# A change to a kernel

A Trainium2 kernel in Tile. Each change is traced through the code before it is run; then its result is given, and at the end why.

## The inputs

From the reference program:

~~~python
D_MODEL = 2048
BATCH = 1
SEQ = 512
DEPTH = 1
DEC_BATCH = 8
DEC_SEQ = 4
PAST_LEN = 4096
PAGE_SIZE = 128
E_CONV = D_MODEL // 2
CONV_W = 3
E_SSM = D_MODEL // 2
GROUP = 16
N_GROUPS = E_SSM // GROUP
P_STATE = 64
N_HEADS = 4
HEAD_DIM = D_MODEL // 8
E_ATTN = N_HEADS * HEAD_DIM
MEM_LEN = 256
N_BRANCH = 3
N_IN = 4 * E_CONV + 2 * E_SSM + 2 * E_ATTN + N_BRANCH * D_MODEL
EPS = 1e-6
kernel_name = "hybrid_conv_s5_memxattn_decode_step"
_drawn_inputs = setup_inputs
def setup_inputs(seed: int = 0) -> dict:
    key = jax.random.key(seed)
    ks = jax.random.split(key, 32)
    f = jnp.float32
    nrm = lambda k, shape, s: jax.random.normal(k, shape, f) * s
    lam_im0 = math.pi * jnp.arange(P_STATE, dtype=f)
    return {
        'x_prompt': nrm(ks[0], (BATCH, SEQ, D_MODEL), 1.0),
        'x_sample': nrm(ks[1], (DEC_BATCH, DEC_SEQ, D_MODEL), 1.0),
        'mem_prompt': nrm(ks[2], (BATCH, MEM_LEN, D_MODEL), 1.0),
        'cache_mem_k': nrm(ks[3], (DEPTH, DEC_BATCH, MEM_LEN, N_HEADS, HEAD_DIM), 1.0),
        'cache_mem_v': nrm(ks[4], (DEPTH, DEC_BATCH, MEM_LEN, N_HEADS, HEAD_DIM), 1.0),
        'state_conv': nrm(ks[5], (DEPTH, DEC_BATCH, CONV_W - 1, E_CONV), 0.5),
        'state_ssm_re': nrm(ks[6], (DEPTH, DEC_BATCH, N_GROUPS, P_STATE), 0.5),
        'state_ssm_im': nrm(ks[7], (DEPTH, DEC_BATCH, N_GROUPS, P_STATE), 0.5),
        'norm_g': 1.0 + nrm(ks[8], (DEPTH, D_MODEL), 0.02),
        'mem_norm_g': 1.0 + nrm(ks[9], (DEPTH, D_MODEL), 0.02),
        'w_in': nrm(ks[10], (DEPTH, D_MODEL, N_IN), D_MODEL ** -0.5),
        'conv_w': nrm(ks[11], (DEPTH, CONV_W, E_CONV), CONV_W ** -0.5),
        'w_conv_out': nrm(ks[12], (DEPTH, E_CONV, D_MODEL), E_CONV ** -0.5),
        'ssm_lambda_re': -0.5 + nrm(ks[13], (DEPTH, N_GROUPS, P_STATE), 0.01),
        'ssm_lambda_im': lam_im0 + nrm(ks[14], (DEPTH, N_GROUPS, P_STATE), 0.01),
        'ssm_log_dt': jax.random.uniform(ks[15], (DEPTH, N_GROUPS), f, math.log(1e-3), math.log(1e-1)),
        'ssm_b_re': nrm(ks[16], (DEPTH, N_GROUPS, P_STATE, GROUP), GROUP ** -0.5),
        'ssm_b_im': nrm(ks[17], (DEPTH, N_GROUPS, P_STATE, GROUP), GROUP ** -0.5),
        'ssm_c_re': nrm(ks[18], (DEPTH, N_GROUPS, GROUP, P_STATE), P_STATE ** -0.5),
        'ssm_c_im': nrm(ks[19], (DEPTH, N_GROUPS, GROUP, P_STATE), P_STATE ** -0.5),
        'ssm_d': 1.0 + nrm(ks[20], (DEPTH, E_SSM), 0.1),
        'w_glu_a': nrm(ks[21], (DEPTH, E_SSM, D_MODEL), E_SSM ** -0.5),
        'w_glu_b': nrm(ks[22], (DEPTH, E_SSM, D_MODEL), E_SSM ** -0.5),
        'w_mem_k': nrm(ks[23], (DEPTH, D_MODEL, E_ATTN), D_MODEL ** -0.5),
        'w_mem_v': nrm(ks[24], (DEPTH, D_MODEL, E_ATTN), D_MODEL ** -0.5),
        'w_attn_out': nrm(ks[25], (DEPTH, E_ATTN, D_MODEL), E_ATTN ** -0.5),
        'w_out': nrm(ks[26], (DEPTH, D_MODEL, D_MODEL), D_MODEL ** -0.5),
        'final_norm_g': 1.0 + nrm(ks[27], (D_MODEL,), 0.02),
    }
def setup_inputs(seed=0):
    import zlib
    import numpy as np
    out = dict(_drawn_inputs(seed))
    spreads = {}
    factors = {'mem_norm_g': 7.656, 'ssm_lambda_re': 16.311, 'ssm_d': 5.037, 'final_norm_g': 7.97}
    for name, (base, spread) in spreads.items():
        noise = np.random.default_rng([zlib.crc32(name.encode()), seed]).standard_normal(out[name].shape)
        drawn = base * np.exp(spread * noise) if base else spread * noise
        out[name] = __import__('jax').numpy.asarray(drawn.astype(out[name].dtype))
    for name, factor in factors.items():
        out[name] = (out[name] * factor).astype(out[name].dtype)
    return out
~~~

## The kernel

This version passes the check below. Parts that the changes do not touch are left out, as marked.

~~~python
from contextlib import ExitStack
import concourse.bass as bass
import concourse.tile as tile
from concourse import mybir
from concourse.masks import make_identity
F32 = mybir.dt.float32
F32R = mybir.dt.float32r
I32 = mybir.dt.int32
AF = mybir.ActivationFunctionType
ALU = mybir.AluOpType
AX = mybir.AxisListType
PSUM = bass.MemoryType.PSUM
DRAM = bass.MemoryType.DRAM
EPS = 1e-6
MAGIC = 12582912.0
D = 2048
E = 1024
T = 544
NH = 272
TP = 512
Q = 8
G = 64
def hybrid_step_kernel(
    tc, x_prompt, x_sample, mem_prompt, cache_mem_k, cache_mem_v, state_conv,
    state_ssm_re, state_ssm_im, norm_g, mem_norm_g, w_in, conv_w, w_conv_out,
    lam_re, lam_im, log_dt, b_re, b_im, c_re, c_im, ssm_d, w_glu_a, w_glu_b,
    w_mem_k, w_mem_v, w_attn_out, w_out, final_norm_g,
    y_prompt, y_sample, new_k, new_v, new_conv_p, new_re_p, new_im_p,
    new_conv_s, new_re_s, new_im_s,
):
    nc = tc.nc
    W_IN = w_in[0]
    V, S, P = nc.vector, nc.scalar, nc.gpsimd
    ctx = ExitStack()
    with ctx:
        const = ctx.enter_context(tc.tile_pool(name="const", bufs=1))
        small = ctx.enter_context(tc.tile_pool(name="small", bufs=6))
# ... lines 38 to 48 stand in the diff
        ys_d = dram.tile([E, T], F32, name="ys_d")
        cv_d = dram.tile([E, T], F32, name="cv_d")
        od_d = dram.tile([E, T], F32, name="od_d")
        gz_d = dram.tile([E, T], F32, name="gz_d")
        gt_d = dram.tile([3, 8, 128, 2, T], F32, name="gt_d")
        kd = dram.tile([16, G, 128], F32, name="kd")
        ident = const.tile([128, 128], F32, name="ident")
        make_identity(nc, ident)
        cw_n = const.tile([56, 128], F32, name="cw_n")
        S.dma_start(out=cw_n[0:24], in_=conv_w[0].rearrange("w (k p) -> (w k) p", p=128))
        S.dma_start(out=cw_n[24:40], in_=norm_g[0].rearrange("(k p) -> k p", p=128))
        S.dma_start(out=cw_n[40:56], in_=mem_norm_g[0].rearrange("(k p) -> k p", p=128))
        cw = const.tile([128, 56], F32, name="cw")
        warm = const.tile([128, 1], F32, name="warm")
        def sqrt_table():
            S.activation(warm, ident[:, 0:1], AF.Sqrt)
        sqrt_table()
        def auxt(name="aux"):
            return aux.tile([128, 512], F32, name=name, tag="aux")
        ct_ps = auxt()
        nc.tensor.transpose(ct_ps[:, :56], cw_n, ident[:56, :56])
        V.tensor_copy(cw, ct_ps[:, :56])
        def split(hi, lo, src):
            S.activation(hi, src, AF.Copy)
# ... lines 73 to 85 stand in the diff
        later = []
        rate = [1]
        def tick(n=None):
            if later:
                later.pop(0)()
            for _ in range(n or rate[0]):
                while bg:
                    try:
                        next(bg[0])
                        break
                    except StopIteration:
                        bg.pop(0)
        def flush():
            while later:
                later.pop(0)()
        def proj(w, col0, rh, rl, nk):
            ps = [ws["mm"].tile([128, 2, 512], F32, name="mmps") for _ in range(2)]
            for blk, hi, lo in stream(w, col0, nk):
                for m in range(2):
                    for q in range(4):
                        kt = blk * 4 + q
                        lh = hi[:, q, m * 128:(m + 1) * 128]
                        ll = lo[:, q, m * 128:(m + 1) * 128]
                        for n in range(2):
                            nc.tensor.matmul(ps[m][:, n, :NH], lh, rh(kt, n),
                                             start=(kt == 0), stop=False)
                        for n in range(2):
                            nc.tensor.matmul(ps[m][:, n, :NH], lh, rl(kt, n),
                                             start=False, stop=False)
                        for n in range(2):
                            nc.tensor.matmul(ps[m][:, n, :NH], ll, rh(kt, n),
                                             start=False, stop=(kt == nk - 1))
                tick()
            return [p[:, :, :NH] for p in ps]
        def two(ap):
            return ap.rearrange("p (n t) -> p n t", n=2)
        def norm_rows(xr, junk, rows, how="act"):
            ss = small.tile([128, 1], F32, name="ss")
            c = {"act": D, "dve": 0, "both": D // 2}[how]
            if c:
                S.activation(junk[:rows, :c], xr[:rows, :c], AF.Square, accum_out=ss[:rows])
            if c < D:
                s2 = small.tile([128, 1], F32, name="ss2") if c else ss
                V.scalar_tensor_tensor(out=junk[:rows, c:], in0=xr[:rows, c:], scalar=1.0,
                                       in1=xr[:rows, c:], op0=ALU.mult, op1=ALU.mult,
                                       accum_out=s2[:rows])
# ... lines 132 to 139 left out
        def rstd_of(ss, rows):
            m = small.tile([128, 1], F32, name="ms")
            V.tensor_scalar(m[:rows], ss[:rows], 1.0 / D, EPS, op0=ALU.mult, op1=ALU.add)
# ... lines 143 to 151 left out
        def transpose_rows(xrs, hi, lo, g0):
            n = len(xrs)
            per = 4 // n
            for kq in range(16 // per):
# ... lines 156 to 161 left out
                for k in range(per):
                    kt = kq * per + k
                    src = pt[:, k * n * 128:(k + 1) * n * 128]
                    g = cw[:, g0 + kt:g0 + kt + 1]
                    S.activation(hi[:, kt, 0:n * 128], src, AF.Copy, scale=g)
                    V.scalar_tensor_tensor(out=lo[:, kt, 0:n * 128], in0=src, scalar=g,
                                           in1=hi[:, kt, 0:n * 128].bitcast(F32),
                                           op0=ALU.mult, op1=ALU.subtract)
        xs = ExitStack()
        xpool = xs.enter_context(tc.tile_pool(name="xpool", bufs=1, side="right", reuse_waits="tile"))
        xh = xpool.tile([128, 16, T], F32R, name="xh")
        xl = xpool.tile([128, 16, T], F32R, name="xl")
# ... lines 174 to 182 left out
        with tc.tile_pool(name="prep", bufs=1, reuse_waits="tile") as prep:
            xrs = [prep.tile([128, D], F32, name=f"xr{i}") for i in range(5)]
            for i in (0, 4, 1, 2, 3):
                load_rows(xrs[i], i)
            for i, how in ((0, "both"), (4, "act"), (1, "both"), (2, "both"), (3, "both")):
                junk = prep.tile([128, D], F32, name="junk", bufs=5)
# ... lines 189 to 196 left out
            split(xh[:, :, TP:T], xl[:, :, TP:T], xd)
            transpose_rows(xrs[:4], xh, xl, 24)
        with tc.tile_pool(name="scp", bufs=1, side="right", reuse_waits="tile") as scp:
# ... lines 200 to 207 left out
        def xrh(kt, n):
            return xh[:, kt, n * NH:(n + 1) * NH]
        def xrl(kt, n):
            return xl[:, kt, n * NH:(n + 1) * NH]
        def s5_work():
            s5s = ExitStack()
            s5t = s5s.enter_context(tc.tile_pool(name="s5t", bufs=1, reuse_waits="tile"))
# ... lines 215 to 217 left out
            with tc.tile_pool(name="par", bufs=1, reuse_waits="tile") as par:
                def pt(name, shape=(G, 64), dt=F32):
                    return par.tile(list(shape), dt, name=name)
# ... lines 221 to 248 left out
                dt_, _ = exp_acc(ld, "dt", (G, 1))
# ... lines 250 to 279 left out
                for _ in range(2):
# ... lines 281 to 285 left out
                PR = pt("PR", (G, 10, 2, 64))
                yield
                PI = pt("PI", (G, 10, 2, 64))
# ... lines 289 to 317 left out
                def cmul(k, i, j):
                    ar, ai = PR[:, 8 - i, 0, :], PI[:, 8 - i, 1, :]
                    br, bi = PR[:, 8 - j, 0, :], PI[:, 8 - j, 1, :]
                    V.tensor_mul(t1, ar, br)
# ... lines 322 to 324 left out
                    V.tensor_mul(t2, ai, br)
# ... lines 326 to 333 left out
                def tab(dst, src, i0, n):
                    pp = auxt()
                    for i in range(n):
                        nc.tensor.transpose(pp[:, i * G:(i + 1) * G],
                                            src[:, i0 + i].rearrange("g r p -> g (r p)"),
# ... lines 339 to 347 left out
            s5 = s5s.enter_context(tc.tile_pool(name="s5", bufs=1, reuse_waits="tile"))
# ... lines 349 to 357 left out
            c0 = cn[0].rearrange("p (q r s) -> p q r s", r=2, s=64)
            c1 = cn[1].rearrange("p (q r s) -> p q r s", r=2, s=64)
            S.dma_start(out=c0[:, :, 0, :], in_=c_re[0].rearrange("g c p -> (g c) p").rearrange("(q r) p -> r q p", r=128))
            S.dma_start(out=c0[:, :, 1, :], in_=c_im[0].rearrange("g c p -> (g c) p").rearrange("(q r) p -> r q p", r=128))
            P.tensor_scalar(c1[:, :, 0, :], c0[:, :, 1, :], -1.0, None, op0=ALU.mult)
            P.tensor_copy(c1[:, :, 1, :], c0[:, :, 0, :])
            P.tensor_copy(c0[:, :, 1, :], c1[:, :, 0, :])
            yield
            for dst, src in ((Cx, cn[0]), (Cs, cn[1])):
                for hf in range(2):
                    pp = auxt()
                    for q in range(4):
                        nc.tensor.transpose(pp[:, q * 128:(q + 1) * 128],
                                            src[:, (hf * 4 + q) * 128:(hf * 4 + q + 1) * 128], ident)
                    V.tensor_copy(dst[:, hf * 512:(hf + 1) * 512], pp)
            bx = slot("bx")
            bs = slot("bs")
            for (o0, src) in ((0, b_re), (64, b_im)):
                S.dma_start(out=v3(bx[o0:o0 + 64]), in_=src[0].rearrange("g p c -> p g c"))
# ... lines 377 to 409 left out
            for q in range(4):
                r = slice(32 * q, 32 * q + 32)
# ... lines 412 to 452 left out
            def load_u(hf):
                gs = slice(32 * hf, 32 * hf + 32)
                for t in range(Q):
                    nc.sync.dma_start(out=U[16 * t:16 * t + 16, gs, 8:72], in_=su_v[:, gs, t * 64:(t + 1) * 64])
                    if t < 4:
                        src = su_v[:, gs, TP + t * 8:TP + t * 8 + 8]
                        nc.sync.dma_start(out=U[16 * t:16 * t + 16, gs, 0:8], in_=src)
                        nc.sync.dma_start(out=U[16 * (t + 4):16 * (t + 4) + 16, gs, 72:80], in_=src)
                    if t % 4 == 3:
                        yield
            for ct in range(8):
# ... lines 464 to 471 left out
                for hf in range(2):
                    pp = auxt()
                    for q in range(4):
                        g = hf * 4 + q
                        nc.tensor.transpose(pp[:, q * 128:(q + 1) * 128],
                                            ab[:, g * 128:(g + 1) * 128], ident)
                    S.copy(bt[:, hf * 512:(hf + 1) * 512], pp)
                for hf in range(2):
                    px = auxt()
                    for q in range(4):
                        g = hf * 4 + q
                        nc.tensor.matmul(px[:, q * 72:(q + 1) * 72], bt[:, g * 128:(g + 1) * 128],
                                         U[:, g0 + g, 8:80], start=True, stop=True)
                    gg = g0 + hf * 4
# ... lines 486 to 525 left out
            for ct in range(8):
# ... lines 527 to 534 left out
                for hf in range(2):
                    py = auxt()
                    for q in range(4):
                        g = hf * 4 + q
# ... lines 539 to 542 left out
                    gg = g0 + hf * 4
                    S.copy(U[:, gg:gg + 4, 0:72], py[:, :288].rearrange("p (g j) -> p g j", j=72))
                if ct % 4 == 3:
                    gs = slice(8 * (ct - 3), 8 * (ct + 1))
# ... lines 547 to 552 left out
            s5s.close()
            yield
        at = {}
        def mem_work():
            ats = ExitStack()
            ap1 = ats.enter_context(tc.tile_pool(name="ap1", bufs=1, reuse_waits="tile"))
            o_all = ap1.tile([128, 8, T], F32, name="o_all")
            qd = ap1.tile([128, 8, 32], F32, name="qd")
            mts = ExitStack()
            mtp = mts.enter_context(tc.tile_pool(name="mtp", bufs=1, reuse_waits="tile"))
# ... lines 563 to 565 left out
            with tc.tile_pool(name="mprep", bufs=1, reuse_waits="tile") as prep:
                mrs = []
                for i in range(2):
                    xr = prep.tile([128, D], F32, name=f"mr{i}")
                    S.dma_start(out=xr, in_=mem_prompt[0, i * 128:(i + 1) * 128, :])
                    junk = prep.tile([128, D], F32, name="mjunk")
                    norm_rows(xr, junk, 128)
                    mrs.append(xr)
                transpose_rows(mrs, mth, mtl, 40)
            at.update(ats=ats, mts=mts, o_all=o_all, qd=qd, mth=mth, mtl=mtl)
        su_done = []
        bg.append(s5_work())
        rate[0] = 2
        with tc.tile_pool(name="sup", bufs=3, side="right", reuse_waits="tile") as sup:
            for p in range(4):
                ps = proj(W_IN, 4 * E + p * 256, xrh, xrl, 16)
                for m in range(2):
                    su_t = sup.tile([128, T], F32, name="su_t")
# ... lines 584 to 586 left out
                if p % 2:
                    su_done.append(p)
        rate[0] = 1
        cvs = ExitStack()
        cvp = cvs.enter_context(tc.tile_pool(name="cvp", bufs=2, side="right", reuse_waits="tile"))
        ncT = cvp.tile([128, 8, 18], F32, name="ncT", bufs=1)
        bg.append(mem_work())
        for p in range(4):
            psc = proj(W_IN, E + p * 256, xrh, xrl, 16)
            ccs = []
            for m in range(2):
                cc = cvp.tile([128, T], F32, name="cc")
                S.copy(two(cc), psc[m])
                ccs.append(cc)
            psh = proj(W_IN, 2 * E + p * 256, xrh, xrl, 16)
            cvo = []
            for m in range(2):
# ... lines 604 to 610 left out
                cv = cvp.tile([128, T], F32, name="cv")
                cvo.append(cv)
                def taps(ct=ct, v=v, vd=vd, cv=cv):
# ... lines 614 to 619 left out
                    for src, sh, o0, n in ((v, 64, 0, TP), (vd, 8, TP, 32)):
                        dst = cv[:, o0:o0 + n]
                        V.tensor_scalar(dst, src[:, 0:n], cw[:, ct:ct + 1], None, op0=ALU.mult)
                        for w in (1, 2):
                            V.scalar_tensor_tensor(out=dst, in0=src[:, w * sh:w * sh + n],
                                                   scalar=cw[:, 8 * w + ct:8 * w + ct + 1], in1=dst,
                                                   op0=ALU.mult, op1=ALU.add)
                later.append(taps)
# ... lines 628 to 632 left out
            for m in range(2):
                ct = 2 * p + m
                sg = cvp.tile([128, T], F32, name="sg")
                S.activation(two(sg), psz[m], AF.Sigmoid)
                V.tensor_mul(two(sg), psz[m], two(sg))
                P.tensor_mul(cvo[m], cvo[m], sg)
                P.dma_start(out=cv_d[ct * 128:(ct + 1) * 128, :], in_=cvo[m])
        ncr = cvp.tile([18, E], F32, name="ncr", tag="row4", bufs=1)
        for hf in range(2):
            pp = auxt()
            for q in range(4):
                nc.tensor.transpose(pp[:18, q * 128:(q + 1) * 128], ncT[:, hf * 4 + q, :], ident)
            V.tensor_copy(ncr[:, hf * 512:(hf + 1) * 512], pp[:18, :])
        P.dma_start(out=new_conv_p[0, 0], in_=ncr[0:2])
        for r in range(2):
            P.dma_start(out=new_conv_s[0, :, r, :], in_=ncr[2 + 8 * r:10 + 8 * r])
        cvs.close()
        tick(1000)
# ... lines 651 to 659 left out
        ap2s = ExitStack()
        ap2 = ap2s.enter_context(tc.tile_pool(name="ap2", bufs=1, reuse_waits="tile"))
        def head_work(hd, qh, ql, kn, vn):
# ... lines 663 to 667 left out
            kh = ap2.tile([128, 2, 256], F32R, name="kh")
            kl = ap2.tile([128, 2, 256], F32R, name="kl")
            split(kh, kl, kT.rearrange("p (a b) -> p a b", a=2))
            vh = ap2.tile([128, 2, 256], F32R, name="vh")
            vl = ap2.tile([128, 2, 256], F32R, name="vl")
            split(vh, vl, vn)
            yield
            p_ts = []
            for lp in range(2):
                sc = auxt()
                for lt in (2 * lp, 2 * lp + 1):
                    scv = sc[:, (lt % 2) * 256:(lt % 2) * 256 + 256]
                    i = 0
                    for dt in range(2):
                        for a, b in ((qh, kh), (qh, kl), (ql, kh)):
# ... lines 683 to 687 left out
                    p_ts.append(p_t)
# ... lines 689 to 691 left out
            for mt in range(2):
# ... lines 693 to 696 left out
                split(ph[:, mt, :], pl[:, mt, :], pT)
# ... lines 698 to 708 left out
        for hd in range(4):
            ps = proj(W_IN, 6 * E + hd * 256, xrh, xrl, 16)
            qh = ap2.tile([128, 2, T], F32R, name="qh")
            ql = ap2.tile([128, 2, T], F32R, name="ql")
            for m in range(2):
                split(two(qh[:, m, :]), two(ql[:, m, :]), ps[m])
                V.tensor_copy(qd[:, hd * 2 + m, :], ps[m][:, 1, 240:272])
            kv = []
            for w, nm, dst in ((w_mem_k[0], "k", new_k), (w_mem_v[0], "v", new_v)):
                ps = ws["mm"].tile([128, 2, 512], F32, name="mmps")
                for blk, hi, lo in stream(w, hd * 256, 16):
                    for mt in range(2):
                        for q in range(4):
                            kt = blk * 4 + q
# ... lines 723 to 725 left out
                            nc.tensor.matmul(o, lh, hi[:, q, :], start=(kt == 0), stop=False)
                            nc.tensor.matmul(o, lh, lo[:, q, :], start=False, stop=False)
                            nc.tensor.matmul(o, ll, hi[:, q, :], start=False, stop=(kt == 15))
                    tick()
# ... lines 730 to 732 left out
                kv.append(nat)
            bg.append(head_work(hd, qh, ql, kv[0], kv[1]))
        def decode_work():
            ap2s.close()
            mts.close()
            with tc.tile_pool(name="ap3", bufs=1, reuse_waits="tile") as ap3:
                kbs, vbs = {}, {}
                def load(d, src, b, name):
                    if b < 8:
                        t = ap3.tile([128, 2, 1024], F32, name=name, bufs=2)
                        P.dma_start(out=t, in_=src[0, b].rearrange("(t p) h d -> p t (h d)", p=128))
# ... lines 744 to 763 left out
                for b in range(8):
# ... lines 765 to 778 left out
                    if prev is not None:
# ... lines 780 to 784 left out
                softmax_rows(sc[:, 0:256], p_t)
                yield
                pp = auxt()
                for mt in range(2):
                    nc.tensor.transpose(pp[:, mt * 128:(mt + 1) * 128], p_t[:, mt * 128:(mt + 1) * 128], ident)
                ppv = pp[:, :256].rearrange("p (t x) -> p t x", t=2)
                for b in range(8):
                    V.tensor_copy(PM[:, b, :, b::8], ppv[:, :, b::8])
                yield
                po = auxt("dpo")
                for b in range(8):
                    vb = vbs.pop(b)
                    for mt in range(2):
                        for hd in range(4):
                            nc.tensor.matmul(po[32 * hd:32 * hd + 32, 0:256], PM[:, b, mt, 32 * hd:32 * hd + 32],
                                             vb[:, mt, hd * 256:(hd + 1) * 256], start=(b == 0 and mt == 0),
                                             stop=(b == 7 and mt == 1))
                    load(vbs, cache_mem_v, b + 2, "vb")
                    if b % 2:
                        yield
                od = ap3.tile([128, 256], F32, name="od")
                V.tensor_copy(od, po[:, 0:256])
                pp = auxt()
                for dt in range(2):
                    nc.tensor.transpose(pp[:, dt * 128:(dt + 1) * 128], od[:, dt * 128:(dt + 1) * 128], ident)
                ov = o_all.rearrange("p (h t) l -> p t h l", t=2)
                V.tensor_copy(ov[:, :, :, TP:T], pp[:, :256].rearrange("p (t h l) -> p t h l", t=2, h=4))
        bg.append(decode_work())
        rate[0] = 2
        with tc.tile_pool(name="azp", bufs=2, side="right", reuse_waits="tile") as azp:
            gzd = azp.tile([128, 8, 32], F32, name="gzd", bufs=1)
            for p in range(4):
                ps = proj(W_IN, 7 * E + p * 256, xrh, xrl, 16)
                for m in range(2):
                    ct = 2 * p + m
                    gz = azp.tile([128, T], F32, name="gz")
                    S.activation(two(gz), ps[m], AF.Sigmoid)
                    V.tensor_mul(two(gz), ps[m], two(gz))
                    P.tensor_copy(gzd[:, ct, :], gz[:, TP:T])
                    P.tensor_mul(o_all[:, ct, 0:TP], o_all[:, ct, 0:TP], gz[:, 0:TP])
            tick(1000)
            V.tensor_mul(o_all[:, :, TP:T], o_all[:, :, TP:T], gzd)
        for ct in range(8):
            S.dma_start(out=od_d[ct * 128:(ct + 1) * 128, :], in_=o_all[:, ct, :])
        ats.close()
# ... lines 830 to 868 stand in the diff
                    P.tensor_mul(st, st, sg)
                    S.activation(sg, st, AF.Square)
                    V.tensor_scalar(sg, sg, 0.044715, 1.0, op0=ALU.mult, op1=ALU.add)
                    P.tensor_mul(sg, sg, st)
                    S.activation(sg, sg, AF.Sigmoid, scale=1.5957691216057308)
                    V.tensor_mul(st, st, sg)
                    S.dma_start(out=gz_d[ct * 128:(ct + 1) * 128, :], in_=st)
# ... lines 876 to 906 stand in the diff
                for k in range(8):
                    for a, t in ((hi, th), (hi, tl), (lo, th)):
                        nc.tensor.matmul(ps, a[:, k, :], t[:, k, :], start=new and i == 0, stop=i == 23,
                                         skip_group_check=not new)
                        i += 1
            s1 = ssm.tile([128, 8, 128], F32, name="sum1")
            pa = psA.tile([128, 512], F32, name="pA")[:, :NH]
            V.tensor_add(s1, a21, a22)
            product(pa, 1, a11, True)
            S.copy(o[0][:, :NH], pa)
            pb = psB.tile([128, 512], F32, name="pB")[:, :NH]
            product(pb, 5, s1, True)
            S.copy(o[1][:, NH:], pb)
            P.tensor_sub(a21, a11, a21)
            V.tensor_sub(a11, s1, a11)
            product(pa, 6, a11, False)
            S.copy(o[0][:, NH:], pa)
            V.tensor_sub(s1, a12, a11)
            product(pb, 3, s1, False)
            V.tensor_add(o[0][:, NH:], pb, o[0][:, NH:])
            product(pa, 7, a21, False)
            V.tensor_add(o[1][:, NH:], pa, o[1][:, NH:])
            pc = psB.tile([128, 512], F32, name="pB")[:, :NH]
            product(pc, 2, a12, True)
# ... lines 931 to 938 stand in the diff
                S.activation(sg[:, 0, :], sg[:, 0, :], AF.Sigmoid)
                S.activation(sg[:, 1, NH:], sg[:, 1, NH:], AF.Sigmoid)
                P.dma_start(out=gt_d[br, jp], in_=sg)
# ... lines 942 to 1004 stand in the diff
                    i = 0
                    for k in range(4):
                        for a, t in ((hi, th), (hi, tl), (lo, th)):
                            nc.tensor.matmul(ps[s], a[:, k, s * 128:(s + 1) * 128], t[:, k, :],
                                             start=new and i == 0, stop=i == 11, skip_group_check=not new)
                            i += 1
            bank = lambda pool, nm: [pool.tile([128, 512], F32, name=nm)[:, :NH] for _ in range(2)]
            t0, t1 = slice(0, NH), slice(NH, T)
            s1 = bp.tile([128, 4, 256], F32, name="bsum")
            pa = bank(pbA, "pbA")
            V.tensor_add(s1, a21, a22)
            product(pa, 1, a11, True)
            for s in range(2):
                S.copy(o[s][:, t0], pa[s])
            pb = bank(pbB, "pbB")
            product(pb, 5, s1, True)
            for s in range(2):
                S.copy(o[2 + s][:, t1], pb[s])
            P.tensor_sub(a21, a11, a21)
            V.tensor_sub(a11, s1, a11)
            product(pa, 6, a11, False)
            for s in range(2):
                S.copy(o[s][:, t1], pa[s])
            V.tensor_sub(s1, a12, a11)
            product(pb, 3, s1, False)
            for s in range(2):
                V.tensor_add(o[s][:, t1], pb[s], o[s][:, t1])
            product(pa, 7, a21, False)
            for s in range(2):
                V.tensor_add(o[2 + s][:, t1], pa[s], o[2 + s][:, t1])
            pc = bank(pbB, "pbB")
            product(pc, 2, a12, True)
            for s in range(2):
                V.tensor_add(o[s][:, t0], pc[s], o[s][:, t0])
            tick()
            product(pa, 4, a22, False)
            for s in range(2):
                S.copy(o[2 + s][:, t0], pa[s])
            tick()
# ... lines 1044 to 1050 stand in the diff
        def outs():
# ... lines 1052 to 1078 stand in the diff
            sg = gate(1, q)
            for m in range(4):
                V.tensor_mul(sg[m], o[m], sg[m])
            o = outs()
            winograd2(w_glu_b[0], q * 512, Fz, o)
            for m in range(4):
                S.activation(o[m], o[m], AF.Sigmoid)
# ... lines 1086 to 1101 stand in the diff
            return ml[kt][:, n * NH:(n + 1) * NH]
        sqrt_table()
        for i in range(5):
            load_rows(yt[i], i)
        fg = fin.tile([128, D], F32, name="fg")
        S.dma_start(out=fg, in_=final_norm_g.partition_broadcast(128))
        ssp = fin.tile([128, 5, 8], F32, name="ssp")
        wlp = ctx.enter_context(tc.tile_pool(name="wlp", bufs=4, reuse_waits="tile"))
        yp_v = y_prompt[0].rearrange("(j t) d -> t j d", t=Q)
        ys_o = y_sample.rearrange("b l d -> l b d")
        def rows_of(i):
            return 128 if i < 4 else 32
        def residual(jp, tiles, oT):
            for i in tiles:
                rows = rows_of(i)
                pp = auxt()
                for m in range(2):
                    nc.tensor.transpose(pp[:rows, m * 128:(m + 1) * 128],
                                        oT[m][:, i * 128:i * 128 + rows], ident)
                yv = yt[i][:rows, jp * 256:(jp + 1) * 256]
                V.tensor_add(yv, pp[:rows, 0:256], yv)
                sq = fin.tile([128, 256], F32, name="sq", bufs=2)
                S.activation(sq[:rows], yv, AF.Square, accum_out=ssp[:rows, i, jp:jp + 1])
                P.tensor_mul(yv, yv, fg[:rows, jp * 256:(jp + 1) * 256])
        def finish(tiles):
            for i in tiles:
                rows = rows_of(i)
                ss = small.tile([128, 1], F32, name="ss")
                V.reduce_sum(out=ss[:rows], in_=ssp[:rows, i, :], axis=AX.X)
                r = rstd_of(ss, rows)
                if i % 2:
                    S.mul(yt[i][:rows], yt[i][:rows], r[:rows, 0:1])
                else:
                    V.tensor_scalar(yt[i][:rows], yt[i][:rows], r[:rows, 0:1], None, op0=ALU.mult)
                if i < 4:
                    for s in range(2):
                        nc.sync.dma_start(out=yp_v[2 * i + s], in_=yt[i][64 * s:64 * s + 64])
                else:
                    for l in range(4):
                        S.dma_start(out=ys_o[l], in_=yt[i][8 * l:8 * l + 8])
        for jp in range(7):
            ps = proj(w_out[0], jp * 256, mrh, mrl, 16)
            oT = [fin.tile([128, T], F32, name="oT", bufs=4) for _ in range(2)]
            for m in range(2):
                S.copy(two(oT[m]), ps[m])
            residual(jp, range(5), oT)
        blocks = list(stream(w_out[0], 7 * 256, 16, wlp))
        ps = [ws["mm"].tile([128, 2, 512], F32, name="mmps") for _ in range(2)]
        oT = [fin.tile([128, T], F32, name="oT", bufs=4) for _ in range(2)]
        for n in range(2):
            for m in range(2):
                for blk, hi, lo in blocks:
                    for q in range(4):
                        kt = blk * 4 + q
                        lh = hi[:, q, m * 128:(m + 1) * 128]
                        ll = lo[:, q, m * 128:(m + 1) * 128]
                        o = ps[m][:, n, :NH]
# ... lines 1159 to 1161 left out
                (S.copy if m else V.tensor_copy)(oT[m][:, n * NH:(n + 1) * NH], ps[m][:, n, :NH])
# ... lines 1163 to 1174 left out
def kernel(**inputs):
# ... lines 1176 to 1182 left out
    for name in _INS:
        a = _np.ascontiguousarray(inputs[name])
        arrays[f"in_{name}_dram"] = a
        args.append(nc.dram_tensor(f"in_{name}_dram", a.shape, _mybir.dt.from_np(a.dtype), kind="ExternalInput").ap())
    for i, (shape, dtype) in enumerate(_OUTS):
        dt = _mybir.dt.from_np(_np.dtype(dtype))
        args.append(nc.dram_tensor(f"out_{i}_dram", shape, dt, kind="ExternalOutput").ap())
# ... lines 1190 to 1192 left out
    return tuple(r.results[0][f"out_{i}_dram"] for i in range(len(_OUTS)))
~~~

## The check

Each version is built for the chip and then run in the instruction-level simulator with its race detector on. The run must end, and the outputs must be finite and agree with the reference within bounds. A version can fail by a data race, a semaphore race, a deadlock, NaN or inf, wrong values, a read of memory that it has not written, or a refusal by the build. The simulator fills memory that was never written with NaN and refuses most reads of bytes that still belong to an earlier tile. Tile gives a tile its slot at its first write; tiles of one tag take their slots in the order in which the code first writes them, while other ready work may be reordered; a deadlock over slots is found when the kernel is built.

## Change 1, to the kernel above

~~~diff
--- before.py
+++ after.py
@@ -38,11 +38,22 @@
         dram = ctx.enter_context(tc.tile_pool(name="dram", bufs=1, space=DRAM))
         aux = ctx.enter_context(tc.tile_pool(name="aux", bufs=4, space=PSUM, side="right"))
         ws = {}
+        wraw = ctx.enter_context(tc.tile_pool(name="wraw", bufs=4, reuse_waits="tile"))
+        whl = ctx.enter_context(tc.tile_pool(name="whl", bufs=2, reuse_waits="tile"))
+        def rings(raw=(), hl=()):
+            ws.update(rawr=[wraw] * 4 + list(raw), hlr=[whl] * 2 + list(hl), nr=0, nh=0)
+        rings()
+        def raw_tile():
+            t = ws["rawr"][ws["nr"] % len(ws["rawr"])].tile([128, 1024], F32, name="raw")
+            ws["nr"] += 1
+            return t
+        def hl_tiles():
+            p = ws["hlr"][ws["nh"] % len(ws["hlr"])]
+            ws["nh"] += 1
+            return p.tile([128, 1024], F32R, name="whi"), p.tile([128, 1024], F32R, name="wlo")
         def open_std():
             st = ws["st"] = ExitStack()
             ctx.callback(st.close)
-            ws["raw"] = st.enter_context(tc.tile_pool(name="wraw", bufs=4, reuse_waits="tile"))
-            ws["hl"] = st.enter_context(tc.tile_pool(name="whl", bufs=2, reuse_waits="tile"))
             ws["mm"] = st.enter_context(tc.tile_pool(name="mm", bufs=2, space=PSUM, reuse_waits="tile"))
         open_std()
         su_d = dram.tile([E, T], F32, name="su_d")
@@ -73,13 +84,16 @@
             V.tensor_sub(lo, src, hi.bitcast(F32))
         def stream(w, col0, nk, pool=None):
             for b in range(nk // 4):
-                raw = ws["raw"].tile([128, 4, 256], F32, name="raw")
+                raw = raw_tile().rearrange("p (k n) -> p k n", k=4)
                 nc.sync.dma_start(
                     out=raw,
                     in_=w[b * 512:(b + 1) * 512, col0:col0 + 256].rearrange(
                         "(k p) n -> p k n", p=128))
-                hi = (pool or ws["hl"]).tile([128, 4, 256], F32R, name="whi")
-                lo = (pool or ws["hl"]).tile([128, 4, 256], F32R, name="wlo")
+                if pool:
+                    hi, lo = (pool.tile([128, 1024], F32R, name=n) for n in ("whi", "wlo"))
+                else:
+                    hi, lo = hl_tiles()
+                hi, lo = (t.rearrange("p (k n) -> p k n", k=4) for t in (hi, lo))
                 split(hi, lo, raw)
                 yield b, hi, lo
         bg = []
@@ -830,39 +844,53 @@
         xts = ExitStack()
         xtp = xts.enter_context(tc.tile_pool(name="xtp", bufs=1, side="right", reuse_waits="tile"))
         XT = {n: (xtp.tile([128, 8, NH], F32R, name=f"xth{n}"), xtp.tile([128, 8, NH], F32R, name=f"xtl{n}"))
-              for n in (4, 5, 6)}
+              for n in (6, 5, 4)}
         blk = lambda kh, n: tuple(x[:, 8 * kh:8 * kh + 8, n * NH:(n + 1) * NH] for x in (xh, xl))
         XT[1], XT[7], XT[2], XT[3] = blk(0, 0), blk(0, 1), blk(1, 0), blk(1, 1)
         szs = ExitStack()
-        szp = szs.enter_context(tc.tile_pool(name="szp", bufs=2, reuse_waits="tile"))
+        szf = szs.enter_context(tc.tile_pool(name="szf", bufs=2, reuse_waits="tile"))
+        szp = szs.enter_context(tc.tile_pool(name="szp", bufs=4, reuse_waits="tile"))
         def factors():
-            for c in range(4):
+            fs = []
+            def adds(c):
                 k2 = slice(2 * c, 2 * c + 2)
                 f = []
-                for n, e in ((1, P), (7, V), (3, P), (2, V)):
-                    t = szp.tile([128, 2, NH], F32, name=f"f{n}", bufs=4 if n == 7 else 2)
-                    e.tensor_add(t, XT[n][0][:, k2].bitcast(F32), XT[n][1][:, k2].bitcast(F32))
+                for n in (1, 7, 3, 2):
+                    t = (szp if n == 7 else szf).tile([128, 2, NH], F32, name=f"f{n}")
+                    P.tensor_add(t, XT[n][0][:, k2].bitcast(F32), XT[n][1][:, k2].bitcast(F32))
                     f.append(t)
-                yield
-                b11, b12, b22, b21 = f
-                V.tensor_sub(b11, b12, b11)
+                fs.append((k2, *f))
+            def subs(c):
+                k2, b11, b12, b22, b21 = fs[c]
+                P.tensor_sub(b11, b12, b11)
                 P.tensor_sub(b12, b22, b12)
-                V.tensor_sub(b22, b22, b11)
+                P.tensor_sub(b22, b22, b11)
                 P.tensor_sub(b21, b21, b22)
-                yield
                 f7.append((b12, k2))
+            def splits(c):
+                k2, b11, b12, b22, b21 = fs[c]
                 for n, t in ((5, b11), (6, b22), (4, b21)):
                     split(XT[n][0][:, k2], XT[n][1][:, k2], t)
+            for c in range(5):
+                if c < 4:
+                    adds(c)
+                    yield
+                if c:
+                    splits(c - 1)
+                    yield
+                if c < 4:
+                    subs(c)
                     yield
         f7 = []
+        rate[0] = 1
         bg.append(factors())
         for p in range(4):
             ps = proj(W_IN, 5 * E + p * 256, xrh, xrl, 16)
             for m in range(2):
                 ct = 2 * p + m
-                st = szp.tile([128, T], F32, name="stage", bufs=4)
+                st = szp.tile([128, T], F32, name="stage")
                 nc.sync.dma_start(out=st, in_=ys_d[ct * 128:(ct + 1) * 128, :])
-                sg = szp.tile([128, T], F32, name="gate", bufs=4)
+                sg = szp.tile([128, T], F32, name="gate")
                 S.activation(two(sg), ps[m], AF.Sigmoid)
                 V.tensor_mul(two(sg), ps[m], two(sg))
                 def gelu(ct=ct, st=st, sg=sg):
@@ -876,31 +904,31 @@
                 later.append(gelu)
         flush()
         tick(1000)
-        for t, k2 in f7:
-            split(XT[7][0][:, k2], XT[7][1][:, k2], t)
+        for i, (t, k2) in enumerate(f7):
+            S.activation(XT[7][0][:, k2], t, AF.Copy)
+            (P if i % 2 else V).tensor_sub(XT[7][1][:, k2], t, XT[7][0][:, k2].bitcast(F32))
         szs.close()
         ws["st"].close()
+        brs = ExitStack()
+        sgp = brs.enter_context(tc.tile_pool(name="sgp", bufs=2, reuse_waits="tile"))
+        bgp = brs.enter_context(tc.tile_pool(name="bgp", bufs=4, reuse_waits="tile"))
         sts = ExitStack()
-        srw = sts.enter_context(tc.tile_pool(name="srw", bufs=3, reuse_waits="tile"))
-        ssm = sts.enter_context(tc.tile_pool(name="ssm", bufs=2, reuse_waits="tile"))
-        shl = sts.enter_context(tc.tile_pool(name="shl", bufs=3, reuse_waits="tile"))
-        sgp = sts.enter_context(tc.tile_pool(name="sgp", bufs=3, reuse_waits="tile"))
+        srw = sts.enter_context(tc.tile_pool(name="srw", bufs=4, reuse_waits="tile"))
+        ssm = sts.enter_context(tc.tile_pool(name="ssm", bufs=1, reuse_waits="tile"))
+        shl = sts.enter_context(tc.tile_pool(name="shl", bufs=1, reuse_waits="tile"))
         psA = sts.enter_context(tc.tile_pool(name="psA", bufs=2, space=PSUM, reuse_waits="tile"))
         psB = sts.enter_context(tc.tile_pool(name="psB", bufs=1, space=PSUM, reuse_waits="tile"))
+        rings([srw] * 4, [shl])
         def winograd(w, col0, XT, o):
-            raw = []
-            for kh in range(2):
-                r = srw.tile([128, 8, 256], F32, name="sraw")
-                for hf in range(2):
-                    r0 = kh * 1024 + hf * 512
-                    nc.sync.dma_start(out=r[:, 4 * hf:4 * hf + 4],
-                                      in_=w[r0:r0 + 512, col0:col0 + 256].rearrange("(k p) n -> p k n", p=128))
-                raw.append(r)
-            a11, a21 = raw[0][:, :, 0:128], raw[0][:, :, 128:256]
-            a12, a22 = raw[1][:, :, 0:128], raw[1][:, :, 128:256]
+            blk = {}
+            for f, kh in ((0, 0), (1, 0), (1, 1), (0, 1)):
+                blk[f, kh] = raw_tile().rearrange("p (k n) -> p k n", k=8)
+                c0 = col0 + 128 * f
+                nc.sync.dma_start(out=blk[f, kh], in_=w[kh * 1024:kh * 1024 + 1024, c0:c0 + 128].rearrange(
+                    "(k p) n -> p k n", p=128))
+            a11, a12, a21, a22 = blk[0, 0], blk[0, 1], blk[1, 0], blk[1, 1]
             def product(ps, n, src, new):
-                hi = shl.tile([128, 8, 128], F32R, name="shi")
-                lo = shl.tile([128, 8, 128], F32R, name="slo")
+                hi, lo = (t.rearrange("p (k n) -> p k n", k=8) for t in hl_tiles())
                 split(hi, lo, src)
                 th, tl = XT[n]
                 i = 0
@@ -931,8 +959,20 @@
             V.tensor_add(o[0][:, :NH], pc, o[0][:, :NH])
             product(pa, 4, a22, False)
             return pa
+        bk = []
+        def load_big(src):
+            for c in range(2):
+                b = []
+                for kh in range(2):
+                    t = bgp.tile([128, 2, T], F32, name="big")
+                    r0 = (4 * kh + 2 * c) * 128
+                    nc.sync.dma_start(out=t, in_=src[r0:r0 + 256, :].rearrange("(k p) t -> p k t", p=128))
+                    b.append(t)
+                bk.append([slice(2 * c, 2 * c + 2), b[0][:, :, :NH], b[0][:, :, NH:], b[1][:, :, :NH], b[1][:, :, NH:]])
         for br in (2, 0, 1):
             for jp in range(8):
+                if (br, jp) == (2, 2):
+                    load_big(od_d)
                 sg = sgp.tile([128, 2, T], F32, name="sgate")
                 pa = winograd(W_IN, 8 * E + br * D + jp * 256, XT, (sg[:, 0, :], sg[:, 1, :]))
                 S.activation(sg[:, 1, :NH], pa, AF.Sigmoid)
@@ -942,63 +982,55 @@
         sts.close()
         xts.close()
         xs.close()
-        brs = ExitStack()
-        fcp = brs.enter_context(tc.tile_pool(name="fcp", bufs=1, side="right", reuse_waits="tile"))
         mgs = ExitStack()
         mgp = mgs.enter_context(tc.tile_pool(name="mgp", bufs=1, reuse_waits="tile"))
         mg = [mgp.tile([128, T], F32, name=f"mg{j}") for j in range(16)]
+        frs = ExitStack()
+        fcp = {}
+        for ns, nb in (((3, 7, 2, 4), 1), ((6,), 2), ((5,), 2), ((1,), 2)):
+            pool = frs.enter_context(tc.tile_pool(name=f"f{ns[0]}p", bufs=nb, side="right", reuse_waits="tile"))
+            fcp.update({n: pool for n in ns})
         bps = ExitStack()
         bp = bps.enter_context(tc.tile_pool(name="bp", bufs=1, reuse_waits="tile"))
+        bxr = bps.enter_context(tc.tile_pool(name="bxr", bufs=1, reuse_waits="tile"))
+        bxh = bps.enter_context(tc.tile_pool(name="bxh", bufs=1, reuse_waits="tile"))
         pbA = bps.enter_context(tc.tile_pool(name="pbA", bufs=2, space=PSUM, reuse_waits="tile"))
         pbB = bps.enter_context(tc.tile_pool(name="pbB", bufs=2, space=PSUM, reuse_waits="tile"))
-        def factor(F, n):
-            F[n] = tuple(fcp.tile([128, 4, NH], F32R, name=f"b{hl}{n}", bufs=2 if n in (1, 5, 6) else 1)
-                         for hl in "hl")
-            return F[n]
-        def factors_of(src, F):
-            bk = []
-            for c in range(2):
-                b = []
-                for kh in range(2):
-                    t = bp.tile([128, 2, T], F32, name="big", bufs=6)
-                    r0 = (4 * kh + 2 * c) * 128
-                    S.dma_start(out=t, in_=src[r0:r0 + 256, :].rearrange("(k p) t -> p k t", p=128))
-                    b.append(t)
-                bk.append((b[0][:, :, :NH], b[0][:, :, NH:], b[1][:, :, :NH], b[1][:, :, NH:]))
+        rings([bxr], [bxh])
+        def build(F, n, c):
+            if n not in F:
+                F[n] = tuple(fcp[n].tile([128, 4, NH], F32R, name=f"b{hl}{n}") for hl in "hl")
+            k2, b11, b12, b21, b22 = bk[c]
+            if n == 5:
+                (P if c else V).tensor_sub(b11, b12, b11)
+            elif n == 6:
+                P.tensor_sub(b12, b22, b12)
+                P.tensor_sub(b11, b22, b11)
+            elif n == 4:
+                P.tensor_sub(b21, b21, b11)
+            src = {1: b11, 5: b11, 6: b11, 3: b22, 7: b12, 2: b21, 4: b21}[n]
+            split(F[n][0][:, k2], F[n][1][:, k2], src)
+            if n == 4 and c:
+                bk.clear()
+        def early(F, src):
+            load_big(src)
             yield
             for n in (1, 5, 6):
-                factor(F, n)
-            rest = []
-            for c, (b11, b12, b21, b22) in enumerate(bk):
-                k2 = slice(2 * c, 2 * c + 2)
-                split(F[1][0][:, k2], F[1][1][:, k2], b11)
-                P.tensor_sub(b11, b12, b11)
-                yield
-                split(F[5][0][:, k2], F[5][1][:, k2], b11)
-                P.tensor_sub(b12, b22, b12)
-                yield
-                P.tensor_sub(b11, b22, b11)
-                split(F[6][0][:, k2], F[6][1][:, k2], b11)
-                yield
-                rest.append((k2, b11, b12, b21, b22))
-            F["rest"] = rest
-        def finish_factors(F):
-            for n, i in ((3, 4), (7, 2), (2, 3), (4, None)):
-                h, l = factor(F, n)
-                for r in F["rest"]:
-                    if i is None:
-                        P.tensor_sub(r[3], r[3], r[1])
-                    split(h[:, r[0]], l[:, r[0]], r[i or 3])
+                for c in range(2):
+                    build(F, n, c)
+                yield
         def winograd2(w, col0, F, o):
             blk = {}
-            for kh, mh_ in ((0, 1), (1, 1), (0, 0), (1, 0)):
-                t = blk[mh_, kh] = bp.tile([128, 4, 256], F32, name="blk", bufs=5)
+            for kh, mh_ in ((0, 0), (0, 1), (1, 1), (1, 0)):
+                t = blk[mh_, kh] = raw_tile().rearrange("p (k n) -> p k n", k=4)
                 nc.sync.dma_start(out=t, in_=w[kh * 512:kh * 512 + 512, col0 + 256 * mh_:col0 + 256 * mh_ + 256]
                                   .rearrange("(k p) n -> p k n", p=128))
             a11, a12, a21, a22 = blk[0, 0], blk[0, 1], blk[1, 0], blk[1, 1]
             def product(ps, n, src, new):
-                hi = bp.tile([128, 4, 256], F32R, name="bhi", bufs=2)
-                lo = bp.tile([128, 4, 256], F32R, name="blo", bufs=2)
+                if n not in F:
+                    for c in range(2):
+                        build(F, n, c)
+                hi, lo = (t.rearrange("p (k n) -> p k n", k=4) for t in hl_tiles())
                 split(hi, lo, src)
                 th, tl = F[n]
                 for s in range(2):
@@ -1044,7 +1076,7 @@
         def gate(br, q):
             out = []
             for i in range(2):
-                sg = bp.tile([128, 2, T], F32, name="big", bufs=6)
+                sg = sgp.tile([128, 2, T], F32, name="sgate")
                 S.dma_start(out=sg, in_=gt_d[br, 2 * q + i])
                 out += [sg[:, 0, :], sg[:, 1, :]]
             return out
@@ -1052,27 +1084,24 @@
             return [bp.tile([128, T], F32, name="bo", bufs=4) for _ in range(4)]
         rate[0] = 1
         Fa, Fc, Fz = {}, {}, {}
-        for _ in factors_of(od_d, Fa):
-            pass
-        finish_factors(Fa)
-        bg.append(factors_of(cv_d, Fc))
         for q in range(4):
             winograd2(w_attn_out[0], q * 512, Fa, mg[4 * q:4 * q + 4])
+            if not q:
+                bg.append(early(Fc, cv_d))
             sg = gate(2, q)
             for m in range(4):
                 V.tensor_mul(mg[4 * q + m], mg[4 * q + m], sg[m])
         tick(1000)
-        finish_factors(Fc)
-        bg.append(factors_of(gz_d, Fz))
         for q in range(4):
             o = outs()
             winograd2(w_conv_out[0], q * 512, Fc, o)
+            if not q:
+                bg.append(early(Fz, gz_d))
             sg = gate(0, q)
             for m in range(4):
                 V.tensor_mul(o[m], o[m], sg[m])
                 P.tensor_add(mg[4 * q + m], mg[4 * q + m], o[m])
         tick(1000)
-        finish_factors(Fz)
         for q in range(4):
             o = outs()
             winograd2(w_glu_a[0], q * 512, Fz, o)
@@ -1086,16 +1115,19 @@
                 V.tensor_mul(sg[m], sg[m], o[m])
                 P.tensor_add(mg[4 * q + m], mg[4 * q + m], sg[m])
         bps.close()
-        brs.close()
+        frs.close()
+        rings()
+        open_std()
+        ytp = ctx.enter_context(tc.tile_pool(name="ytp", bufs=1, side="right", reuse_waits="tile"))
+        yt = [ytp.tile([128, D], F32, name=f"yt{i}") for i in range(5)]
         mhp = ctx.enter_context(tc.tile_pool(name="mhp", bufs=1, side="right", reuse_waits="tile"))
         mh = [mhp.tile([128, T], F32R, name=f"mh{j}") for j in range(16)]
         ml = [mhp.tile([128, T], F32R, name=f"ml{j}") for j in range(16)]
         for j in range(16):
             split(mh[j], ml[j], mg[j])
         mgs.close()
-        open_std()
+        brs.close()
         fin = ctx.enter_context(tc.tile_pool(name="fin", bufs=1, reuse_waits="tile"))
-        yt = [fin.tile([128, D], F32, name=f"yt{i}") for i in range(5)]
         def mrh(kt, n):
             return mh[kt][:, n * NH:(n + 1) * NH]
         def mrl(kt, n):
~~~

### Trace

1. The hunks, in order.
 - Hunk 1: pools `wraw` (4 bufs) and `whl` (2) become permanent; `rings`, `raw_tile` and `hl_tiles` rotate over pools; `open_std` keeps only PSUM `mm`.
 - Hunk 2: `stream` takes flat 1024-column tiles and views them as `[128,4,256]`.
 - Hunk 3: `XT` is created in the order 6, 5, 4; new pool `szf`; `factors` is staged as adds, splits, subs; `rate[0] = 1`.
 - Hunk 4: the f7 split is divided between V and P; `sgp` and `bgp` move into `brs` on the left; `winograd` loads four `[128,8,128]` blocks.
 - Hunk 5: `load_big`, called at `(2, 2)` for `od_d`.
 - Hunk 6: `fcp` becomes four right-side pools in `frs`; `build` and `early`; `winograd2` takes blocks and hi/lo pairs from the rings.
 - Hunk 7: gates come from `sgp`. Hunk 8: factor calls are replaced by lazy builds.
 - Hunk 9: `ytp` on the right, and a new close order.

2. Rings in `stream`. `rawr` is `wraw` four times, so each call rotates in one pool, as before. A whi and a wlo of 4096 B each equal the old `[128,4,256]` size. The views are taken by `.rearrange`, and `hi.bitcast(F32)` then acts on an AP, as on the slices passed by `split(xh[:, :, TP:T], ...)`. The last `list(stream(..., wlp))` needs four live pairs, and `wlp` has bufs=4.

3. `factors`, by hand. c=0: adds(0), subs(0). c=1: adds(1), splits(0), subs(1). c=2: adds(2), splits(1), subs(2). c=4: splits(3). Does adds(2) take an `szf` slot still wanted? Slots hold c=0 and c=1; the last reader of c=0's b11, b22, b21 is splits(0), emitted before adds(2). `f7` keeps b12 for four c's, and `szp` has 4 bufs for `f7`. There are 12 steps and 16 ticks, then `tick(1000)`. The operands unpack as f1, f7, f3, f2, that is b11, b12, b22, b21, with the old arithmetic.

4. Overwrite of XT[7]. It aliases `xh`/`xl`, the proj operands. The loop `for i, (t, k2) in enumerate(f7)` is emitted after all four `proj` calls, so the recorded write-after-read edges cover it. The P form reads and writes SBUF only: fp32 `t`, bitcast hi, F32R lo. Pool is barred from PSUM, which does not enter here. The Trainium skill does not say that Pool may not emit F32R; no printed line refuses it.

5. `winograd` blocks. Old `a21` was raw[0] columns 128:256, that is kh=0, f=1; new `a21 = blk[1, 0]` with key (f, kh). `a12` is kh=1, f=0 in both. Rows are `kh*1024 + k*128 + p`, as before. Each call takes four tiles of an eight-entry ring: the first four from `wraw`, the second call from `srw`, the third from `wraw` again, waiting only on call one. hi/lo rotate over whl, whl, shl; any pair needs only the pair three products earlier to be read. `sum1` has one live tile per call, so bufs=1 orders successive calls without a cycle.

6. Space in the `winograd` phase, in bytes. Right: xh and xl 69632, xtp 6×8704 = 52224. Left: wraw 16384, whl 16384, sgp 2×4352 = 8704, bgp 4×4352 = 17408, srw 16384, ssm 4096, shl 8192. Sum: 209408. The limit is 224 KiB less the 16 KiB descriptor scratch, about 208 KiB by the Trainium skill's SBUF page. That leaves about 3,400. Visible `const` tiles are ident 512, cw_n 512, cw 224 and warm 32: 1280. The remaining bytes, about 2,100, have to hold `small` and any `const` tile in omitted lines; `small` takes six slots per tag, at 32 B a tile 192 per tag. ss, ss2 and ms are printed; the rest of the tags stand in omitted lines. The total cannot be fully closed, but no printed tile exceeds it.

7. Space in the later phases. `bp` phase: 32768 + 8704 + 17408 + mg 34816 + factors (4×8704 + 3×17408 = 87040) + bo 8704 + bsum 4096 + bxr 4096 + bxh 8192 = 205824. Handover: 32768 + 26112 + 34816 + yt 40960 + mh/ml 69632 = 204288. Both lie below the step 6 peak. PSUM: aux 4 banks, with mm 4, or psA+psB 3, or pbA+pbB 4; never more than 8.

8. Pool nesting. Left: brs (sgp, bgp), then sts, closed before mgp, then bps. Closing goes bps, mgs, brs, top first. Right: xts, xs, then frs, then ytp and mhp. `fin` opens on the left after `brs.close()`. PSUM `mm` reopens after pbA and pbB are closed.

9. `build` arithmetic. `bk` entries are (k2, b11, b12, b21, b22). Product order is 1, 5, 6, 3, 7, 2, 4. n=1 splits b11; n=5 makes b11 = b12-b11; n=6 makes b12 = b22-b12, then b11 = b22-b11. n=3 reads b22 untouched, n=7 the new b12, n=2 the old b21, n=4 b21-b11. All agree with the removed `factors_of` and `finish_factors`.

10. Does `bk` ever hold two sources? For Fa, q=0 builds all seven and n=4 with c=1 clears it; only then `bg.append(early(Fc, cv_d))`. `tick(1000)` finishes Fc's 1, 5, 6. Conv q=0 builds 3, 7, 2, 4 and clears; only then Fz is queued. The glu_b pass finds every n in F. `early` runs in ticks between products of attention, which read Fa alone by then.

11. Could slots deadlock? `fcp` for 1, 5, 6 has two buffers: Fc beside Fa, Fz into Fa's after attention. 3, 7, 2, 4 have one: Fc[3] is written at conv q=0, after attention's last read in program order. The second `load_big` waits on the four bigs, all read by q=0 of the previous stage. `gate` takes two sgate tiles of 2; their readers are emitted before the next `gate`. The ring of five in `winograd2`: q=1 takes bxr and three wraw tiles, the wraw tiles awaiting only q=0. Every wait points backward in emission order.

12. DRAM order. `od_d`, `cv_d` and `gz_d` are dram tiles written before `load_big` is emitted, and `gt_d` is stored before its gate is read; Tile derives these waits although the loads move to nc.sync.

13. No fault is found. The riskiest new access is the lazy `build` on shared `bk` tiles, closed by `bk.clear()` followed by the append of `early`. The residual risk is the margin of about 3,400 bytes in step 6, with some `small` tags unseen. The forecast is a pass.

Verdict before the run: it passes the check (chance of passing: 75 in 100).

### Result

The version passed the check.

## Why change 1 passed

A near version read memory that it had not written, or went out of bounds:

~~~text
RuntimeError: Attempt to read data for sbuf tensor bh6_17583 (id: 1487) accessed memory that's potentially conflicting with
  - xh_100 (line 186, 
~~~

From that version to this one:

~~~diff
--- before.py
+++ after.py
@@ -1005,5 +1005,5 @@
                 (P if c else V).tensor_sub(b11, b12, b11)
             elif n == 6:
-                P.tensor_sub(b12, b12, b22)
+                P.tensor_sub(b12, b22, b12)
                 P.tensor_sub(b11, b22, b11)
             elif n == 4:
@@ -1019,5 +1019,5 @@
                 for c in range(2):
                     build(F, n, c)
-                    yield
+                yield
         def winograd2(w, col0, F, o):
             blk = {}
@@ -1092,4 +1092,5 @@
             for m in range(4):
                 V.tensor_mul(mg[4 * q + m], mg[4 * q + m], sg[m])
+        tick(1000)
         for q in range(4):
             o = outs()
@@ -1101,4 +1102,5 @@
                 V.tensor_mul(o[m], o[m], sg[m])
                 P.tensor_add(mg[4 * q + m], mg[4 * q + m], o[m])
+        tick(1000)
         for q in range(4):
             o = outs()
~~~

`product` builds a factor only when it is wholly absent: `if n not in F`. `build` registers the pair as soon as its first half starts (`F[n] = tuple(...)`), so a half-built factor would count as finished. Here `early` builds both halves of a factor before its `yield`, and `tick(1000)` drains it before the next stage.

The near version yielded after each half and had neither drain. `early` is queued after q=0. The three remaining `winograd2` calls make two `tick()` each at `rate[0] = 1`: six steps. They run the load, then n=1 twice, n=5 twice, and only c=0 of n=6. `product(pa, 6, a11, False)` then finds 6 in F and reads an upper half not yet written: the seventh step falls to the first `tick()` of conv q=0, after that read. Those bytes last belonged to `xh`, whose closed space the right-side factor pools reuse; hence `bh6` against `xh_100`. The message does not name the stage; likely Fc, whose n=6 pair takes the second, fresh slot. The first differing line is a separate fault that this message does not report: `P.tensor_sub(b12, b12, b22)` gives factor 7 the opposite sign to the arithmetic of step 9.

In the passing version the load and three factors need four steps, so six suffice even without the drains (not run). The deciding rule, that membership in F must mean both halves are written, comes from the code; the refusal comes from the message.

The trace in hindsight. The forecast was right. Step 10 came nearest to it: "`tick(1000)` finishes Fc's 1, 5, 6". It did not ask what `if n not in F` does with a half-built pair, and step 13 placed the risk on `bk.clear()` and the `bk` tiles instead. Recounted sums agree: 209408, 205824 and 204288 bytes, 12 steps of `factors` against 16 ticks. Step 6 rested on left-out lines for the `small` tags, and step 4 left open whether Pool may write F32R; the build's acceptance settles both for the checker, the second not for the chip.

To carry over. When a change builds operands lazily behind a membership test and also builds them in background steps, count the steps available before the first read, and check that no yield can leave an entry registered but half-written, or that a drain precedes the read.
